# A change to a kernel

A Trainium2 kernel in raw Bass. Each change is traced through the code before it is run; then its result is given, and at the end why.

## The inputs

From the reference program:

~~~python
D_MODEL = 1024
BATCH = 1
SEQ = 512
DEPTH = 1
CHUNK = 64
Q_BLOCK = 128
EPS = 1e-6
NEG_INF = -1e30
N_ATTN_HEADS = 8
HEAD_DIM = D_MODEL // (2 * N_ATTN_HEADS)
V_HEAD_DIM = 2 * HEAD_DIM
QK_WIDTH = N_ATTN_HEADS * 2 * HEAD_DIM
ATTN_WIDTH = N_ATTN_HEADS * V_HEAD_DIM
D_RNN = (5 * D_MODEL) // 4
RNN_BLOCK = 64
N_RNN_BLOCKS = D_RNN // RNN_BLOCK
CONV_WIDTH = 4
RG_C = 8.0
N_BRANCH = 2
IN_SPLITS = (QK_WIDTH, 2 * QK_WIDTH, 2 * QK_WIDTH + ATTN_WIDTH,
             2 * QK_WIDTH + ATTN_WIDTH + D_RNN, 2 * QK_WIDTH + ATTN_WIDTH + 2 * D_RNN)
IN_COLS = 2 * QK_WIDTH + ATTN_WIDTH + 2 * D_RNN + N_BRANCH * D_MODEL
PEER_HEADS = 8
PEER_N_KEYS = 128
PEER_N_EXPERTS = PEER_N_KEYS ** 2
PEER_QDIM = 256
PEER_HALF = PEER_QDIM // 2
PEER_TOPK = 16
PEER_BLOCK = 128
MEM_LEN = 256
HEAD_DIM_2 = 64
ATTN_WIDTH_2 = D_MODEL // 2
N_Q_HEADS = ATTN_WIDTH_2 // HEAD_DIM_2
N_KV_HEADS = N_Q_HEADS // 4
Q_PER_KV = N_Q_HEADS // N_KV_HEADS
WINDOW = 128
BLOCK = 128
def setup_inputs(seed=0):
    out = dict(first_inputs(seed))
    for name, value in second_inputs(seed + 1).items():
        if name != "x":
            out[name + "_2"] = value
    return out
def setup_inputs(seed=0):
    import zlib
    import numpy as np
    out = dict(_drawn_inputs(seed))
    spreads = {}
    factors = {'b_gate': 4.836,
     'q_norm_g': 3.118,
     'k_norm_g': 2.879,
     'lambda_k2': 5.692,
     'subln_g': 2.781,
     'b_rg_a': 8.0,
     'b_rg_x': 8.0,
     'g_ffn1_2': 2.948,
     'g_mix_2': 3.229,
     'g_q_2': 8.0,
     'g_k_2': 8.0,
     'sinks_2': 200.0,
     'b_dw_2': 17.972,
     'g_conv_ln_2': 17.658,
     'b_conv_ln_2': 44.163,
     'g_mem_2': 8.0,
     'g_mq_2': 8.0,
     'g_mk_2': 8.0,
     'g_ffn2_2': 3.291}
    for name, (base, spread) in spreads.items():
        noise = np.random.default_rng([zlib.crc32(name.encode()), seed]).standard_normal(out[name].shape)
        drawn = base * np.exp(spread * noise) if base else spread * noise
        out[name] = jnp.asarray(drawn.astype(out[name].dtype))
    for name, factor in factors.items():
        out[name] = (out[name] * factor).astype(out[name].dtype)
    return out
~~~

## The kernel

This version passes the check below. Parts that the changes do not touch are left out, as marked.

~~~python
from contextlib import ExitStack
import concourse.bass as bass
from concourse import mybir
F32 = mybir.dt.float32
F32R = mybir.dt.float32r
BF16 = mybir.dt.bfloat16
U32 = mybir.dt.uint32
I32 = mybir.dt.int32
ALU = mybir.AluOpType
ACT = mybir.ActivationFunctionType
AX_X = mybir.AxisListType.X
T = 512
# ... lines 13 to 30 left out
NP = _cols()
# ... lines 32 to 55 left out
    for step in peer_order():
# ... lines 57 to 63 left out
        for half in range(2):
# ... lines 65 to 79 left out
    def __init__(self, sem, step=1):
        self.sem, self.step, self.n, self.at = sem, step, 0, {}
    def up(self, *names):
        self.n += self.step
        for name in names:
            self.at[name] = self.n
        return self.sem
class Blank:
    def then_inc(self, sem, n):
        return self
# ... lines 90 to 95 left out
class Waits:
    def __init__(self, eng, units):
        self.eng, self.seen, self.units, self.j = eng, {}, units, 0
    def wait_ge(self, signal, name):
        counting = not self.eng
        v = name if isinstance(name, int) else signal.at.get(name, 0) if counting else signal.at[name]
        if v > self.seen.get(id(signal), 0) and not counting:
            self.seen[id(signal)] = v
            self.eng.wait_ge(signal.sem, v)
    def unit(self, name, i):
        j = self.j
        assert self.units[j][:2] == (name, i), (self.units[j], name, i)
        self.j += 1
        return j
def f(ap):
    return ap.bitcast(F32)
def attention_order():
    out, ready, past, o_wait = [], {}, {"scores": -1, "values": -1}, []
    def proj():
        for h in range(8):
            out.append(("q0", h))
            yield
            out.append(("q1", h))
            while past["scores"] < h - 2:
                yield
            out.append(("qraw", h))
            yield
            out.append(("k0", h))
            yield
            out.append(("k1", h))
            yield
            ors = tuple(o_wait)
            o_wait.clear()
            out.append(("v0", h))
            yield
            out.append(("v1", h, ors))
            ready[h] = 1
            yield
            while past["values"] < h - 2:
                yield
            out.append(("vraw", h, ors))
            yield
            out.append(("rows", h))
            ready[h] = 2
            yield
# ... lines 141 to 147 stand in the diff
        if 1 <= n <= 32:
            out.append(("weigh", n - 1))
        next(side, None)
        if n < 32:
            while ready.get(n // 4, 0) < 1:
                next(side)
            out.append(("scores", n))
# ... lines 155 to 160 stand in the diff
                next(side)
            out.append(("values", n - 2))
            if (n - 2) % 4 == 3:
                past["values"] = h
# ... lines 165 to 171 stand in the diff
    def u(n):
        nonlocal s
        for _ in range(min(n, 1024 - s)):
            out.append(("u", s))
            s += 1
# ... lines 177 to 180 left out
    for n, step in enumerate((("top", 0, 0), ("top", 0, 1), ("cand", 0), ("best", 0), ("pick", 0, 0), ("pick", 0, 1), ("share", 0))):
        out.append(step + ((0, 2),))
        u((4, 4, 8, 8, 4, 4, 8)[n])
    for h in range(8):
        bs = (0 if h else 2, 4)
        for c in range(2):
            if h < 7:
                out.append(("pq", h + 1, c))
# ... lines 189 to 205 stand in the diff
        out.append(("rows", q))
    for q in range(16):
        if q + 3 < 16:
            out.append(("rows", q + 3))
# ... lines 210 to 220 left out
def mixer_unit(step, late=False):
    what, at = step[0], 1 if late else 0
    if what in ("v2", "u0", "ug0"):
        return "w_in2", {"v2": 5, "u0": 6, "ug0": 8}[what], 1024
    if what == "proj" and step[2] == at:
# ... lines 226 to 229 left out
    if what == "early" and step[2] == at:
        return "w_out2", step[1], 1024
    return None
def mixer_order():
    out, queries, mem, projected, held, rows = [], {0}, set(), set(), set(), set()
    bank = {("q", 0): (1, None), ("qs", 0): (1, ("q", 0)), ("qt", 0): (1, ("qs", 0))}
    before = {0: "kt", 1: ("qt", 0), 4: "ug0"}
    past, turn = {"scores": -1, "taps": 0}, [0]
    def take(x):
# ... lines 239 to 244 left out
        bank[x] = (b, before[b])
        before[b] = x
# ... lines 247 to 249 left out
    def fill():
        for x in (("q", 1), "u1", "ug1", ("q", 2), 0, ("q", 3), 1, ("q", 4), 2, ("q", 5), 3):
# ... lines 252 to 257 left out
            while not take(x):
                yield
            for p in range(3):
                out.append(("proj", x, p))
# ... lines 262 to 271 left out
        while 3 not in rows or 5 not in queries:
            yield
        for m in range(3):
            while m == 2 and "cs2" not in bank or not take(("o2", m)):
                yield
            for p in range(2):
                out.append(("early", m, p))
                yield
        while ("cparts",) not in out:
            yield
# ... lines 282 to 287 stand in the diff
                yield
# ... lines 289 to 294 stand in the diff
            done(("qs", i))
            yield
            out.append(("qscale", i))
            yield
            if i < 4:
                while not take(("qt", i)):
# ... lines 301 to 305 left out
                yield
# ... lines 307 to 313 stand in the diff
                done(("ms", c))
                yield
                while not take(("mr", c)):
# ... lines 317 to 323 left out
        while past["taps"] < 3 or ("cj", 29) not in out:
# ... lines 325 to 327 left out
        while not take("cs1"):
# ... lines 329 to 334 left out
        while not take("cs2"):
# ... lines 336 to 345 left out
    taps = iter([("c0",)] + [("cj", j) for j in range(30)])
    def tap():
        step = next(taps, None)
# ... lines 349 to 354 stand in the diff
    for n in range(26):
        if n < 24:
            i = n // 4
            while i not in queries or (i > 3 and i - 4 not in mem):
# ... lines 359 to 371 left out
        for row in late:
            out.append(("low", row))
            rows.add(row)
# ... lines 375 to 382 left out
    for step in taps:
# ... lines 384 to 386 left out
    for g in (side, beside):
        for _ in g:
            pass
    return out, bank
def build(nc, a, out):
    with ExitStack() as ctx:
        signals = []
        def signal(name, step=1):
            signals.append(Signal(ctx.enter_context(nc.semaphore(name)), step))
            return signals[-1]
# ... lines 397 to 404 left out
        NRAW, NW = 5, 5
        raw_t, _ = at("raw", NRAW * 1024, F32)
        whl_t, _ = at("whl", NW * 2048, F32R)
        X_t, _ = at("X", 4096, F32)
        H_t, h_off = at("H", 8192, F32R)
        GA_t, _ = at("GA", 8192, F32, offset=h_off)
        S_t, s_off = at("S", 16384, F32R)
        ST_t, _ = at("ST", 16384, F32, offset=s_off)
        scr_t, scr_off = at("scr", 10 * 512, F32)
        scr_r, _ = at("scr_r", 10 * 512, F32R, offset=scr_off)
        pad_t, pad_off = at("pad", 2 * 544, F32)
        pad_r, _ = at("pad_r", 2 * 544, F32R, offset=pad_off)
        place_t, _ = at("place", 512, I32, offset=pad_off)
        cst_t, _ = at("cst", NC_, F32)
        prm_t, _ = at("prm", NP, F32)
        cos_t, _ = at("rope", 1024, F32)
        idb_t, _ = at("idb", 128, BF16, size=2)
        m2b_t, _ = at("m2b", 256, BF16, size=2)
        m1b_t, _ = at("m1b", 64, BF16, size=2)
        sm_t, _ = at("sm", 256, F32)
        su_t, _ = at("su", 256, U32)
        assert pos[0] <= nc.sbuf_usable_end
        pb = ctx.enter_context(nc.psum_tensor("pb", [128, 4096], F32))
        bank = [pb[:, 512 * i:512 * i + 512] for i in range(8)]
# ... lines 429 to 435 left out
        ident, ones, blk, iota = cst(C_ID, 128), cst(C_ONE, 128), cst(C_BLK, 128), cst(C_IOTA, 128)
        perm, invf, eps, eps2, hpi = cst(C_PERM, 128), cst(C_INVF, 1), cst(C_EPS, 1), cst(C_EPS2, 1), cst(C_HPI, 1)
        def cut(ap, n, w=512):
            return [ap[:, w * k:w * k + w] for k in range(n)]
        X = cut(X_t, 8)
# ... lines 441 to 443 left out
        ST = ST_t[:, :]
        units = unit_order()
        unit_at = {u[:2]: j for j, u in enumerate(units)}
# ... lines 447 to 456 left out
        prod, act, dve, pool = signal("pe_products"), signal("act_results"), signal("dve_results"), signal("pool_results")
        w_hi, w_lo = signal("weight_high_parts"), signal("weight_low_parts")
        w_in = [signal(f"weights_landed{i}", 16) for i in range(NRAW)]
        x_in = [signal(f"x_landed{i}", 16) for i in range(4)]
        cst_in, prm_in, lam_in = signal("constants_landed", 16), signal("parameters_landed", 16), signal("lambdas_landed", 16)
        pos_in, mem_in = signal("positions_landed", 16), [signal(f"memory_landed{i}", 16) for i in range(4)]
        gate_out = [signal(f"gate_stored{i}", 16) for i in range(3)]
        gate_in = [signal(f"gate_landed{i}", 16) for i in range(4)]
        spilled = [signal(f"acts_stored{i}", 16) for i in range(3)]
        zeroed = signal("table_of_weights_cleared", 16)
        put_in = [signal(f"shares_added{i}", 16) for i in range(3)]
        tail_in, picked = signal("last_tokens_lists_landed", 16), signal("last_tokens_acts_landed", 16)
        row_in = [signal(f"rows_of_second_table_landed{i}", 16) for i in range(4)]
        gd_in = [signal(f"first_weights_landed{i}", 16) for i in range(4)]
        g_out = [signal(f"shares_stored{i}", 16) for i in range(2)]
        ga_in = [signal(f"acts_and_weights_landed{i}", 16) for i in range(4)]
        x_out = signal("result_stored", 16)
# ... lines 474 to 480 left out
        oh, ol, ohf, olf = cut(S_t, 8), cut(S_t[:, 4096:8192], 8), cut(ST_t, 8), cut(ST_t[:, 4096:8192], 8)
# ... lines 482 to 488 left out
        gh, gl, first_q = oh, ol, (sum_sq, one_sq)
        o_root = [scr[8]] * 7 + [scr[7]]
# ... lines 491 to 528 left out
        yh, yl, yhf, ylf = cut(S_t, 8), cut(S_t[:, 4096:8192], 8), cut(ST_t, 8), cut(ST_t[:, 4096:8192], 8)
# ... lines 530 to 569 left out
        def tensor(eng, e):
# ... lines 571 to 575 left out
            def linear(j, o, hh, hl, ready, done, ks=range(8), kk=8, n=T, start=True, stop=True):
                q.wait_ge(w_lo, j + 1)
                for k in ks:
                    q.wait_ge(dve, ready[k])
                    c = slice(128 * k, 128 * k + 128)
                    last = triple(o[:, 0:n], whi(j)[:, c], wlo(j)[:, c], hh[k], hl[k],
                                  start and k == 0, stop and k == kk - 1)
                if k == kk - 1:
                    last.then_inc(prod.up(("w", j), done), 1)
# ... lines 585 to 595 left out
            def sum_of(tag):
                q.wait_ge(pool, ("sq", tag))
                e.matmul(bank[7], ones, sum_sq, start=True, stop=True, skip_group_check=True).then_inc(
# ... lines 599 to 629 left out
            def recurrence():
# ... lines 631 to 661 left out
                begun = [q.unit("w_brr", 2 * m + 1) for m in range(3)]
# ... lines 663 to 670 left out
            def first_attention():
                for step in attention:
# ... lines 673 to 679 left out
                    elif what == "k0":
                        if h:
                            q.wait_ge(act, ("gate_raw", h - 1))
# ... lines 683 to 686 left out
                    elif what == "k1":
                        q.wait_ge(act, ("q_sq", h))
                        e.matmul(bank[0], blk, qkf[h % 2][0], start=True, stop=True, skip_group_check=True).then_inc(
                            prod.up(("qs", h)), 1)
                        linear(jk, bank[1], Hh, Hl, h1, ("k", h), range(4, 8))
                    elif what == "v0":
# ... lines 693 to 696 left out
                        e.matmul(bank[1], blk, qkf[h % 2][2], start=True, stop=True, skip_group_check=True).then_inc(
                            prod.up(("ks", h)), 1)
                        linear(jv, bank[0], Hh, Hl, h1, None, range(2, 5))
                    elif what == "v1":
                        before = ("k_ln", h)
                        for o in step[2]:
                            q.wait_ge(act, before)
                            q.wait_ge(act, ("o_sq", o))
                            e.matmul(bank[1], ones, ohf[o], start=True, stop=True, skip_group_check=True).then_inc(
                                prod.up(("os", o)), 1)
                            before = ("o_ln", o)
                        linear(jv, bank[0], Hh, Hl, h1, ("v", h), range(5, 8))
                    elif what == "rows":
# ... lines 710 to 713 left out
                        last.then_inc(prod.up(("rows", h)), 1)
                    elif what == "g0":
                        q.wait_ge(act, ("k_ln", h))
                        q.wait_ge(act, before)
                        jg = q.unit("w_in", 44 + h)
                        linear(jg, bank[1], Hh, Hl, h1, None, range(4))
                    elif what == "g1":
                        linear(jg, bank[1], Hh, Hl, h1, ("gate", h), range(4, 8))
                    elif what == "scores":
# ... lines 723 to 725 left out
                        if n > 1:
                            q.wait_ge(act, ("exp", n - 2))
# ... lines 728 to 733 left out
                        for x, y, start in ((q_h, k_h, True), (q_h, k_l, False), (q_l, k_h, False)):
                            for c, b in enumerate(b2):
                                r = slice(64 * c, 64 * c + 64)
                                e.matmul(b[:, 0:keys], x[r, t], y[r, 0:keys], start=start, stop=False, skip_group_check=True)
                        for b in b2:
                            last = e.matmul(b[:, keys - 64:keys], idb_t[:, :], m1b_t[:, :], start=False, stop=True,
                                            skip_group_check=True)
# ... lines 741 to 752 left out
                    elif what == "values":
# ... lines 754 to 756 left out
                        if qb == 0:
                            q.wait_ge(act, ("o_sq", h - 1) if h else ("x_sig", 9))
                        for k in range(qb + 1):
                            c = slice(128 * k, 128 * k + 128)
                            last = triple(obank[:, 128 * qb:128 * qb + 128], vv[h % 2][0][:, c], vv[h % 2][1][:, c],
# ... lines 762 to 781 stand in the diff
                    elif m == 1:
                        q.wait_ge(act, before_out)
                    else:
                        q.wait_ge(dve, ("x", "1", m - 2))
                    linear(q.unit("w_out", m), bank[m % 2], mh, ml, [("merged", k) for k in range(8)], ("out", m))
            before_out = ("o_ln", 7)
            def experts():
                q.wait_ge(act, ("o_sq", 7))
                h2 = [("h", "2", k) for k in range(8)]
                ju = None
                for step in choice:
                    what = step[0]
                    if what == "u":
# ... lines 795 to 801 left out
                        linear(ju, bank[i % 2], Hh, Hl, h2, ("u", i), (k,))
                    elif what == "pq":
                        h, c = step[1:]
                        n = 2 * h + c
# ... lines 806 to 812 stand in the diff
                            q.wait_ge(dve, ("pq", n - 2))
                            linear(j, bank[pq_bank[c]], Hh, Hl, h2, ("pq", n))
                    elif what == "sk":
# ... lines 816 to 820 left out
                        q.wait_ge(dve, ("top", n - 2) if n > 1 else ("bra", 7))
# ... lines 822 to 833 left out
                    elif what == "g":
# ... lines 835 to 839 left out
                        last = e.matmul(bank[gbank[n % 4]][:, c], hot2[n % 4][:, c], hot1[n % 4][:, c], start=True, stop=True,
                                        skip_group_check=True)
                        if k % 4 == 3:
                            last.then_inc(prod.up(("g", n)), 1)
                for g in range(16):
                    w = wac[g % 2]
                    for half in range(2):
                        for p in range(4):
                            j = q.unit("pv", (2 * g + half) * 4 + p)
                            q.wait_ge(w_lo, j + 1)
                            q.wait_ge(dve, ("wact", g, p))
                            for i in range(2):
                                for d in range(4):
                                    m = 4 * half + d
# ... lines 854 to 863 left out
                                    if (g, p, i) == (15, 3, 1):
                                        q.wait_ge(dve, ("tail", 63))
# ... lines 866 to 906 left out
            def mixer():
# ... lines 908 to 919 left out
                def empty(x):
                    b, before = mixbank[x]
                    if before:
                        q.wait_ge(*mixed_out(before))
                    return bank[b]
                jx = {}
                for step in mixing:
# ... lines 927 to 930 left out
                    elif what == "u0":
                        q.wait_ge(act, ("mk_sq", 1))
                        linear(q.unit("w_in2", 6), bank[3], Hh, Hl, hx, ("u2", 0))
                    elif what == "ug0":
                        q.wait_ge(act, ("mv_raw", 0))
                        linear(q.unit("w_in2", 8), bank[4], Hh, Hl, hx, ("ug2", 0))
                    elif what == "kroot":
                        q.wait_ge(act, "k2_sq")
                        e.matmul(bank[0], blk, khf, start=True, stop=True, skip_group_check=True).then_inc(prod.up("ks2"), 1)
                    elif what == "kturn":
                        q.wait_ge(act, "k2_ln")
                        q.wait_ge(dve, "k2_scaled")
                        e.matmul(bank[0], perm, klf, start=True, stop=True, skip_group_check=True).then_inc(
# ... lines 944 to 950 left out
                    elif what == "proj":
# ... lines 952 to 956 left out
                        linear(jx[x], bank[mixbank[x][0]], Hh, Hl, hx, done, (range(3), range(3, 6), range(6, 8))[p])
# ... lines 958 to 971 left out
                    elif what == "early":
                        m, p = step[1:]
                        if p == 0:
# ... lines 975 to 981 stand in the diff
                        q.wait_ge(act, ("mq_sq", i))
                        e.matmul(b, blk, qdf[i % 2][0], start=True, stop=True, skip_group_check=True).then_inc(
                            prod.up(("mqs", i)), 1)
                    elif what == "qturn":
                        i = step[1]
                        b = empty(("qt", i))
                        q.wait_ge(dve, ("mq_scaled", i))
                        e.matmul(b, perm, qdf[i % 2][1], start=True, stop=True, skip_group_check=True).then_inc(
                            prod.up(("mqt", i)), 1)
                    elif what == "mroot":
# ... lines 992 to 994 left out
                        e.matmul(b[:, 0:256], blk, mkhf[c], start=True, stop=True, skip_group_check=True).then_inc(
# ... lines 996 to 1004 left out
                    elif what == "csum1":
                        b = empty("cs1")
                        q.wait_ge(dve, ("cv", 29))
                        e.matmul(b, ones, ylf[4], start=True, stop=False, skip_group_check=True)
                        q.wait_ge(act, "c_raw")
                        e.matmul(b, ones, ylf[5], start=False, stop=True, skip_group_check=True).then_inc(
                            prod.up("csum1"), 1)
                    elif what == "csum2":
                        b = empty("cs2")
                        q.wait_ge(act, ("c_sq", 1))
                        e.matmul(b, ones, yhf[4], start=True, stop=False, skip_group_check=True)
                        e.matmul(b, ones, yhf[5], start=False, stop=True, skip_group_check=True).then_inc(
                            prod.up("csum2"), 1)
                    elif what == "scores":
                        n = step[1]
                        i, qb = n // 4, n % 4
                        first, _, key = mix_from(n)
# ... lines 1022 to 1032 left out
                        for x, y in ((0, k_h), (0, k_l), (1, k_h)):
                            for c in range(2):
                                r = slice(64 * c, 64 * c + 64)
                                last = e.matmul(both[:, c, first:256], qd[i % 2][x][r, t], y[r, k], start=x == 0 and y is k_h,
                                                stop=x == 1 and i > 3, skip_group_check=True)
                        for c in range(2) if i < 4 else ():
                            last = e.matmul(both[:, c, first:256], idb_t[:, :], m2b_t[:, first:256], start=False, stop=True,
                                            skip_group_check=True)
# ... lines 1041 to 1050 left out
                    elif what == "values":
                        n = step[1]
                        first, _, key = mix_from(n)
# ... lines 1054 to 1065 left out
                for m in range(8):
                    b, before = out_bank[m]
# ... lines 1068 to 1074 stand in the diff
            experts()
            ffn("3")
            mixer()
            ffn("5")
        def scalar(eng, e):
# ... lines 1080 to 1090 left out
            def copy(o, x):
                return e.activation(o, x, ACT.Copy)
            def split(upto):
                while hi_done[0] < min(upto, len(units)):
# ... lines 1095 to 1101 left out
            def root(name, src, r, width, sum_of, gain=1.0, bias=None):
                ln, rs = name
                q.wait_ge(prod, sum_of)
                run(ACT.Ln, r, src, scale=gain / width, bias=eps if bias is None else bias).then_inc(act.up(ln), 1)
                q.wait_ge(act, act.n)
                run(ACT.Exp, r, r, scale=-0.5).then_inc(act.up(rs), 1)
# ... lines 1108 to 1110 left out
            def norm(tag, sq, r, b, hi, mid=lambda: None, free=()):
                mid()
                root((("ln", tag), ("rstd", tag)), b, r, D, ("sums", tag))
# ... lines 1114 to 1205 left out
                        weights("w_brr", 2 * m)
                    weights("w_brr", 2 * m + 1)
# ... lines 1208 to 1214 stand in the diff
                        q.wait_ge(prod, ("q", h))
# ... lines 1216 to 1218 left out
                    elif what == "k1":
                        q.wait_ge(dve, ("q", h - 1) if h else ("m", 7))
                        root((("q_ln", h), ("q_r", h)), bank[0], scr[6], 64, ("qs", h))
# ... lines 1222 to 1224 left out
                    elif what == "v0":
# ... lines 1226 to 1229 left out
                        root((("k_ln", h), ("k_r", h)), bank[1], scr[7], 64, ("ks", h))
                        q.wait_ge(dve, ("k_scaled", h))
                        copy(qk[i][2], qkf[i][3]).then_inc(act.up(("k_hi", h)), 1)
                    elif what == "v1":
                        for o in step[2]:
                            q.wait_ge(dve, ("o", o - 1) if o else 0)
                            root((("o_ln", o), ("o_r", o)), bank[1], o_root[o], 128, ("os", o), 1.0 / 0.64, eps2)
                    elif what == "vraw":
# ... lines 1238 to 1241 left out
                        for o in step[2]:
                            q.wait_ge(dve, ("o_scaled", o))
                            copy(oh[o], olf[o]).then_inc(act.up(("o_hi", o)), 1)
                    elif what == "rows":
                        q.wait_ge(prod, ("rows", h))
                        copy(vv[i][0], bank[0]).then_inc(act.up(("v_hi", h)), 1)
                    elif what == "g1":
# ... lines 1249 to 1251 left out
                        copy(scr[9], bank[1]).then_inc(act.up(("gate_raw", h)), 1)
                    elif what == "scores":
# ... lines 1254 to 1264 left out
                        last.then_inc(act.up(("exp", n)), 1)
# ... lines 1266 to 1272 left out
                    elif what == "values" and step[1] % 4 == 3:
                        h = step[1] // 4
                        q.wait_ge(prod, ("values", step[1]))
# ... lines 1276 to 1287 stand in the diff
                    q.wait_ge(gate_in[m % 4], ("gate", 8 + m))
                    run(ACT.Sigmoid, s, s, bias=prm("b_gate", m)).then_inc(act.up(("agate", m)), 1)
                    weights("w_bra", m)
# ... lines 1291 to 1298 left out
            def experts():
                norm("2", scr, scr[8], bank[7], Hh, lambda: split(unit_at["w_pq", 0] + NW - 1))
# ... lines 1301 to 1392 left out
            def mixer():
# ... lines 1394 to 1407 left out
                for step in mixing:
                    what = step[0]
                    unit = mixer_unit(step)
                    if unit and step[:2] == ("early", 2):
# ... lines 1412 to 1418 left out
                    elif what == "kroot":
                        root(("k2_ln", "k2_r"), bank[0], scr[7], 64, "ks2")
# ... lines 1421 to 1442 left out
                    elif what == "qraw":
# ... lines 1444 to 1448 left out
                        copy(qdf[i % 2][1], b)
# ... lines 1450 to 1456 stand in the diff
                        q.wait_ge(dve, ("mq_turned", i) if i < 4 else ("mq_scaled", i))
# ... lines 1458 to 1464 stand in the diff
                        q.wait_ge(prod, ("mr", c))
                        copy(mvh[c], bank[mixbank["mr", c][0]][:, 0:256]).then_inc(act.up(("mv_hi", c)), 1)
                        q.wait_ge(dve, ("mk_scaled", c))
# ... lines 1468 to 1475 left out
                    elif what == "csum2":
                        root(("c_ln", "c_r"), bank[mixbank["cs2"][0]], scr[6], 256, "csum2")
                    elif what == "cscale":
# ... lines 1479 to 1481 left out
                        for c in range(2):
                            q.wait_ge(act, ("c_silu", c))
                            copy(yh[4 + c], ylf[4 + c]).then_inc(act.up(("y_hi", 4 + c)), 1)
                    elif what == "soft":
                        n = step[1]
                        first, end, _ = mix_from(n)
# ... lines 1488 to 1502 left out
                    elif what == "mixed":
# ... lines 1504 to 1508 left out
                        if n % 4 == 3:
                            q.wait_ge(act, ("mixed", n))
                            copy(yh[row], ylf[row]).then_inc(act.up(("y_hi", row)), 1)
# ... lines 1512 to 1523 left out
        def vector(eng, e):
            q, lo_done = Waits(eng, units), [0]
            def then(inst, *names):
                inst.then_inc(dve.up(*names), 1)
                q.wait_ge(dve, dve.n)
            def tt(o, x, y, op):
                return e.tensor_tensor(o, x, y, op)
# ... lines 1531 to 1670 left out
            def scaled_o(heads):
                for o in heads:
                    q.wait_ge(act, ("o_r", o))
                    stt(olf[o], olf[o], prm("subln_g"), o_root[o], ALU.mult, ALU.mult).then_inc(dve.up(("o_scaled", o)), 1)
                    q.wait_ge(act, ("o_hi", o))
                    tt(ol[o], olf[o], f(oh[o]), ALU.subtract).then_inc(dve.up(("o", o)), 1)
# ... lines 1677 to 1683 left out
                    then(stt(mx, mx, 0.125, sink, ALU.mult, ALU.max))
                    ts(nm, mx, -1.0, ALU.mult).then_inc(dve.up(("mmax", n)), 1)
# ... lines 1686 to 1692 stand in the diff
                        q.wait_ge(act, ("q_r", h))
                        stt(qkf[i][1], qkf[i][1], prm("q_norm_g"), scr[6], ALU.mult, ALU.mult).then_inc(dve.up(("q_scaled", h)), 1)
# ... lines 1695 to 1701 left out
                    elif what == "vraw":
                        scaled_o(step[2])
                    elif what == "rows":
# ... lines 1705 to 1710 left out
                    elif what == "weigh":
# ... lines 1712 to 1715 left out
                        q.wait_ge(act, ("exp", n))
# ... lines 1717 to 1720 left out
                    elif what == "turn":
                        n = step[1]
                        keys = 128 * (n % 4 + 1)
                        q.wait_ge(act, ("turn_hi", n))
# ... lines 1725 to 1738 stand in the diff
                for m in range(8):
                    weights("w_out", m)
# ... lines 1741 to 1757 left out
            def experts():
                norm("2", X, gains("norm2_g"), scr, scr[8], Hh, Hl)
                q.wait_ge(prod, ("out", 7))
                for step in choice:
# ... lines 1762 to 1842 left out
                    elif what == "rows":
                        n = step[1]
                        if n == 4:
                            q.wait_ge(tail_in, "lists")
# ... lines 1847 to 1857 left out
                for g in range(16):
                    for half in range(2):
                        for p in range(4):
                            weights("pv", (2 * g + half) * 4 + p)
                            if half == 0 and g < 15:
# ... lines 1863 to 1869 stand in the diff
                            tt(X[m][:, t], X[m][:, t], bank[m][:, t], ALU.add).then_inc(dve.up(("pv", g, m)), 1)
                            if g == 15 and m > 4:
                                gained("3", m - 1, "g_ffn1_2", Hh, Hl, ("h", "3", m - 1))
                gained("3", 7, "g_ffn1_2", Hh, Hl, ("h", "3", 7))
            def tail(j):
                if j == -1:
                    q.wait_ge(picked, ("pick", 63))
                    then(tt(tail_w, share_t, act_t, ALU.mult))
                elif 0 <= j < 64:
                    w = tail_w[:, j:j + 1]
                    q.wait_ge(row_in[j % 4], ("row", j))
                    if j == 0:
                        ts(tail_sum, tail_row[0], w, ALU.mult).then_inc(dve.up(("tail", 0)), 1)
                    else:
                        q.wait_ge(dve, ("tail", j - 1))
                        stt(tail_sum, tail_row[j % 4], w, tail_sum, ALU.mult, ALU.add).then_inc(dve.up(("tail", j)), 1)
# ... lines 1886 to 1896 left out
            def ffn(tag):
                f_ = "1" if tag == "3" else "2"
                beside = before_mixer() if tag == "3" else iter(())
                for gi in range(4):
# ... lines 1901 to 1914 left out
                    if gi:
                        for m in range(8):
# ... lines 1917 to 1920 left out
                            if gi > 1:
                                next(beside, None)
# ... lines 1923 to 1941 left out
            def mixer():
# ... lines 1943 to 1951 left out
                for step in mixing:
# ... lines 1953 to 2027 left out
                    elif what == "cparts":
                        for c in range(2):
                            q.wait_ge(act, ("y_hi", 4 + c))
                            tt(yl[4 + c], ylf[4 + c], f(yh[4 + c]), ALU.subtract).then_inc(dve.up(("y", 4 + c)), 1)
                    elif what == "soft":
                        n = step[1]
                        first, end, _ = mix_from(n)
# ... lines 2035 to 2057 left out
                    elif what == "low":
                        row = step[1] if step[1] < 4 else step[1] + 2
                        q.wait_ge(act, ("y_hi", row))
                        tt(yl[row], ylf[row], f(yh[row]), ALU.subtract).then_inc(dve.up(("y", row)), 1)
                for m in range(8):
                    if m > 2:
                        weights("w_out2", m)
                    q.wait_ge(prod, ("out2", m))
# ... lines 2066 to 2070 left out
            def by_position(x, s, b, turned, sin_done, done, before=None):
                q.wait_ge(prod, turned)
                if before:
                    q.wait_ge(dve, before)
# ... lines 2075 to 2085 left out
        def gpsimd(eng, e):
# ... lines 2087 to 2116 left out
            q.wait_ge(tail_in, "lists")
            q.wait_ge(dve, "experts")
# ... lines 2119 to 2124 stand in the diff
            q.wait_ge(prod, "over")
            for j in range(64):
                if j > 3:
                    q.wait_ge(dve, ("tail", j - 4))
                e.indirect_dma_start(tail_row[j % 4], None, a["pv_rows"],
# ... lines 2130 to 2137 left out
        def sync(eng, e):
            q, loaded = Waits(eng, units), [0]
            def load(upto):
                while loaded[0] < min(upto, len(units)):
# ... lines 2142 to 2195 left out
            def first_attention():
                for step in attention:
# ... lines 2198 to 2202 left out
                    elif what == "g1":
                        q.wait_ge(act, ("gate_raw", h))
# ... lines 2205 to 2319 left out
        def _(eng):
            sync(eng, eng)
        @block.scalar
        def _(eng):
            scalar(eng, eng)
        @block.vector
        def _(eng):
            vector(eng, eng)
        @block.gpsimd
        def _(eng):
            gpsimd(eng, eng)
        @block.tensor
        def _(eng):
# ... lines 2333 to 2362 left out
    d["w_bra"] = tiles(z["w_br_attn"][0])
# ... lines 2364 to 2437 left out
~~~

## The check

Each version is built for the chip and then run in the instruction-level simulator with its race detector on. The run must end, and the outputs must be finite and agree with the reference within bounds. A version can fail by a data race, a semaphore race, a deadlock, NaN or inf, wrong values, a read of memory that it has not written, or a refusal by the build. The simulator fills memory that was never written with NaN and refuses most reads of bytes that still belong to an earlier tile. The race detector takes semaphore waits and drains, with what follows from them, as order. Queue order serves between TensorE's matmuls and transposes, except in the row-tile case below; on another engine it does not order a compute instruction's write after an earlier compute instruction's read, whatever the distance. It also counts as data races, when nothing orders them, two engines on one PSUM bank and 32-partition quadrant, reads included; two matmuls from different row tiles of one tiling mode into one bank and quadrant; and two Pool instructions in which different Q7 cores both read or both write the same 16 partitions, the cores being counted from each operand's start partition. A wait on an engine's compute instruction covers its earlier compute instructions. Most reads of SBUF or PSUM bytes last written under another tensor's name are refused, padding included.

## Change 1, to the kernel above

~~~diff
--- before.py
+++ after.py
@@ -141,7 +141,14 @@
             out.append(("g0", h))
             yield
             out.append(("g1", h))
-    side = proj()
+        while 6 not in o_wait:
+            yield
+        yield
+        out.append(("last", 6))
+    side, begun = proj(), iter([(m, ks) for m in range(3) for ks in ((0, 3), (3, 6))] + [(m, (6, 7)) for m in range(3)])
+    def begin(n):
+        for _ in range(n):
+            out.append(("begin",) + next(begun))
     for n in range(34):
         if n >= 2:
             out.append(("turn", n - 2))
@@ -155,6 +162,8 @@
             if n % 4 == 3:
                 past["scores"] = n // 4
         next(side, None)
+        if n > 30:
+            begin(n - 30 if n < 33 else 1)
         if n >= 2:
             h = (n - 2) // 4
             while ready[h] < 2:
@@ -165,7 +174,9 @@
                 o_wait.append(h)
     for _ in side:
         pass
-    out.append(("last", tuple(o_wait)))
+    begin(2)
+    out.append(("last", 7))
+    begin(3)
     return out
 def peer_order():
     out, s = [], 0
@@ -189,17 +200,17 @@
             out.append(("top", h, c, bs))
             if h < 7:
                 out.append(("lo", h + 1, c))
-            u(8 + 8 * c)
+            u(8 + 8 * c if h else 8)
         for c, step in enumerate(("cand", "best")):
             out.append((step, h, bs))
             if h < 7:
                 out.append(("sk", h + 1, c))
-            u(8)
+            u(8 if h else 8 * c)
         for c in range(2):
             out.append(("pick", h, c, bs))
-            u(8)
+            u(8 if h else 8 * c)
         out.append(("share", h, bs))
-        u(8)
+        u(24 if h == 7 else 8 if h else 0)
     out.append(("over",))
     u(8)
     for q in range(3):
@@ -282,6 +293,11 @@
         for m in range(3):
             out.append(("early", m, 2))
             yield
+        while 4 not in rows:
+            yield
+        for m in range(3):
+            out.append(("early", m, 3))
+            yield
     def chain():
         for i in range(1, 6):
             while ("q", i) not in projected or past["scores"] < i - 2:
@@ -289,6 +305,8 @@
             out.append(("qraw", i))
             done(("q", i))
             yield
+            if i in (2, 3):
+                yield
             while not take(("qs", i)):
                 yield
             out.append(("qroot", i))
@@ -307,7 +325,7 @@
             out.append(("qparts", i))
             queries.add(i)
             yield
-            for c in range(2) if i == 1 else ():
+            for c in (i - 2,) if i in (2, 3) else ():
                 while not take(("ms", c)):
                     yield
                 out.append(("mroot", c))
@@ -349,6 +367,7 @@
         if step:
             out.append(step)
     side, beside, late = fill(), chain(), []
+    next(side)
     def more():
         next(side, None)
         next(beside, None)
@@ -762,20 +781,22 @@
                                           dts[n % 2][0][:, c], dts[n % 2][1][:, c], k == 0, k == qb)
                         last.then_inc(prod.up(("values", n)), 1)
                     elif what == "last":
-                        before = ("gate_raw", 7)
-                        for o in step[1]:
-                            q.wait_ge(act, before)
-                            q.wait_ge(act, ("o_sq", o))
-                            e.matmul(bank[1], ones, ohf[o], start=True, stop=True, skip_group_check=True).then_inc(
-                                prod.up(("os", o)), 1)
-                            before = ("o_ln", o)
+                        q.wait_ge(act, ("gate_raw", 7) if h == 6 else ("o_ln", 6))
+                        q.wait_ge(act, ("o_sq", h))
+                        e.matmul(bank[1], ones, ohf[h], start=True, stop=True, skip_group_check=True).then_inc(
+                            prod.up(("os", h)), 1)
+                    elif what == "begin":
+                        m, ks = step[1:]
+                        if ks[0] == 0:
+                            q.unit("w_bra", m)
+                            q.wait_ge(act, ("exp", 30) if m < 2 else ("exp", 31))
+                        linear(unit_at["w_bra", m], bank[2 + m], oh, ol, [("o", k) for k in range(8)], None, range(*ks))
             def merge():
                 for m in range(8):
-                    if m < 2:
-                        q.wait_ge(act, ("exp", 30))
-                    else:
-                        q.wait_ge(dve, ("bra", m - 2))
-                    linear(q.unit("w_bra", m), bank[2 + m % 2], oh, ol, [("o", h) for h in range(8)], ("bra", m))
+                    if m > 2:
+                        q.wait_ge(dve, ("bra", m - 3))
+                    linear(q.unit("w_bra", m) if m > 2 else unit_at["w_bra", m], bank[2 + m % 3], oh, ol,
+                           [("o", h) for h in range(8)], ("bra", m), range(8) if m > 2 else range(7, 8))
                 for m in range(8):
                     if m == 0:
                         q.wait_ge(dve, ("v", 7))
@@ -806,7 +827,7 @@
                         j = q.unit("w_pq", n)
                         if n == 0:
                             q.unit("w_pq", 1)
-                            q.wait_ge(dve, ("bra", 6))
+                            q.wait_ge(dve, ("bra", 7))
                             q.wait_ge(dve, ("turned", 31))
                             two(j, (bank[pq_bank[0]], bank[pq_bank[1]]), gh, gl, [("g", "2", k) for k in range(8)], (("pq", 0), ("pq", 1)), "2")
                         else:
@@ -975,7 +996,7 @@
                             jx["out", m] = q.unit("w_out2", m)
                             empty(("o2", m))
                         linear(jx["out", m], bank[mixbank["o2", m][0]], yh, yl, [("y", k) for k in range(8)], None,
-                               range(2 * p, 2 * p + 2))
+                               range(2 * p, 2 * p + 2 - p // 3))
                     elif what == "qroot":
                         i = step[1]
                         b = empty(("qs", i))
@@ -1068,7 +1089,7 @@
                     if before:
                         q.wait_ge(*before)
                     j = jx["out", m] if m < 3 else q.unit("w_out2", m)
-                    linear(j, bank[b], yh, yl, [("y", k) for k in range(8)], ("out2", m), range(6, 8) if m < 3 else range(8))
+                    linear(j, bank[b], yh, yl, [("y", k) for k in range(8)], ("out2", m), range(7, 8) if m < 3 else range(8))
             recurrence()
             first_attention()
             merge()
@@ -1208,7 +1229,7 @@
             def first_attention():
                 for step in attention:
                     what, h = step[0], step[1]
-                    i = h % 2 if what != "last" else 0
+                    i = h % 2
                     if what in ("q0", "k0", "v0", "g0"):
                         weights("w_in", {"q0": 0, "k0": 8, "v0": 16, "g0": 44}[what] + h)
                     if what == "qraw":
@@ -1276,12 +1297,10 @@
                         copy(olf[h], obank)
                         run(ACT.Square, ohf[h], obank).then_inc(act.up(("o_sq", h)), 1)
                     elif what == "last":
-                        for o in step[1]:
-                            q.wait_ge(dve, ("o", 5))
-                            root((("o_ln", o), ("o_r", o)), bank[1], o_root[o], 128, ("os", o), 1.0 / 0.64, eps2)
-                        for o in step[1]:
-                            q.wait_ge(dve, ("o_scaled", o))
-                            copy(oh[o], olf[o]).then_inc(act.up(("o_hi", o)), 1)
+                        q.wait_ge(dve, ("o", 5))
+                        root((("o_ln", h), ("o_r", h)), bank[1], o_root[h], 128, ("os", h), 1.0 / 0.64, eps2)
+                        q.wait_ge(dve, ("o_scaled", h))
+                        copy(oh[h], olf[h]).then_inc(act.up(("o_hi", h)), 1)
             def merge():
                 for m in range(8):
                     s = scr[m % 4]
@@ -1450,7 +1469,7 @@
                         run(ACT.Square, qdf[i % 2][0], b).then_inc(act.up(("mq_sq", i)), 1)
                     elif what == "qroot":
                         i = step[1]
-                        q.wait_ge(dve, ("mk_scaled", 1) if i == 2 else ("mq_scaled", i - 1) if i else ("h", "4", 7))
+                        q.wait_ge(dve, ("mk_scaled", i - 3) if i in (3, 4) else ("mq_scaled", i - 1) if i else ("h", "4", 7))
                         root((("mq_ln", i), ("mq_r", i)), bank[mixbank["qs", i][0]], scr[8], 64, ("mqs", i))
                     elif what == "qparts":
                         i = step[1]
@@ -1458,7 +1477,7 @@
                         copy(qd[i % 2][0], qdf[i % 2][1]).then_inc(act.up(("mq_hi", i)), 1)
                     elif what == "mroot":
                         c = step[1]
-                        q.wait_ge(dve, ("mk_scaled", 0) if c else ("mq_scaled", 1))
+                        q.wait_ge(dve, ("mq_scaled", 2 + c))
                         root((("mk_ln", c), ("mk_r", c)), bank[mixbank["ms", c][0]][:, 0:256], scr[8][:, 0:256], 64, ("ms", c))
                     elif what == "mparts":
                         c = step[1]
@@ -1686,7 +1705,7 @@
             def first_attention():
                 for step in attention:
                     what, h = step[0], step[1]
-                    i = h % 2 if what != "last" else 0
+                    i = h % 2
                     if what in ("q0", "k0", "v0", "g0"):
                         weights("w_in", {"q0": 0, "k0": 8, "v0": 16, "g0": 44}[what] + h)
                     if what == "k1":
@@ -1725,14 +1744,14 @@
                         tt(dts[n % 2][1][:, 0:keys], tbank[:, 0:keys], f(dts[n % 2][0][:, 0:keys]), ALU.subtract).then_inc(
                             dve.up(("turned", n)), 1)
                     elif what == "last":
-                        scaled_o(step[1])
+                        scaled_o((h,))
             def merge():
                 for m in range(8):
                     s = scr[m % 4]
                     weights("w_bra", m)
                     q.wait_ge(act, ("agate", m))
                     q.wait_ge(prod, ("bra", m))
-                    then(tt(s, bank[2 + m % 2], s, ALU.mult), ("bra", m))
+                    then(tt(s, bank[2 + m % 3], s, ALU.mult), ("bra", m))
                     tt(s, s, X[m], ALU.add).then_inc(dve.up(("sum", m)), 1)
                     q.wait_ge(act, ("merged_hi", m))
                     tt(ml[m], s, f(mh[m]), ALU.subtract).then_inc(dve.up(("merged", m)), 1)
@@ -1863,7 +1882,7 @@
                                 acts(g + 1, (p,))
                             elif half and g == 15:
                                 gained("3", p, "g_ffn1_2", Hh, Hl, ("h", "3", p))
-                            tail(8 * g + 4 * half + p - 32)
+                            tail(8 * g + 4 * half + p - 40)
                         for d in range(4):
                             m, t = 4 * half + d, slice(0, TD if g < 15 else T)
                             q.wait_ge(prod, ("pv", g, m))
@@ -2119,6 +2138,8 @@
             for i in range(3):
                 q.wait_ge(spilled[(125 + i) % 3], ("act", 125 + i))
             for j in range(64):
+                if j > 1:
+                    q.wait_ge(picked, ("pick", j - 2))
                 e.indirect_dma_start(act_t[:, j:j + 1], None, a_rows,
                                      bass.IndirectOffsetOnAxis(ap=picks[:, j:j + 1], axis=0)).then_inc(
                     picked.up(("pick", j)), 16)
~~~

### Trace

1. The hunks, in order:
 - `attention_order`: one `("last", 6)` from `proj`, nine `("begin", m, ks)` steps, `("last", 7)`.
 - `peer_order`: fewer `u` steps for head 0, more for head 7.
 - `mixer_order`: `early` part 3; an extra yield for i in 2, 3; `mroot` moved to i = 2 and 3; `next(side)` before the loop.
 - TensorE: `last` per head on bank 1; `begin` on banks 2, 3, 4; `merge` on `bank[2 + m % 3]`; `w_pq` waits `("bra", 7)`; `early` and `out2` ranges.
 - ScalarE: `last` per head; the `mq` and `mk` root waits.
 - VectorE: `last` per head, `bank[2 + m % 3]`, tail offset 40.
 - GpSimd: a wait on `picked` inside the loop of 64 gathers.

2. Is `begin` exhausted exactly? The iterator holds 6 + 3 = 9 entries. The loop takes 1 at n = 31, 2 at n = 32 and 1 at n = 33. Then come `begin(2)`, making 6, `("last", 7)`, and `begin(3)`, making 9. The three (6, 7) entries follow `last 7`; each waits only `("o", 6)`. No `StopIteration` arises.

3. Can `("last", 6)` appear too early? `o_wait` receives 6 when n - 2 = 27, so n = 29. `proj` then passes its `while` and one further yield. If it lags, `for _ in side` flushes it before `last 7`. PE waits `("gate_raw", 7)` and `("o_sq", 6)` before writing bank 1. For head 7 it waits `("o_ln", 6)`, which is the ScalarE read of that bank. Bank 1 is ordered.

4. `o_root` is `scr[8]` for head 6 and `scr[7]` for head 7. ScalarE waits `("o", 5)`, closing the last use of `scr[8]` by head 5; head 7 takes another row. `scaled_o((h,))` waits `("o_r", h)` and then `("o_hi", h)`, and ScalarE supplies `o_hi` after `o_scaled`. This pair does not cycle. The index `i = h % 2` is safe, as `step[1]` is now an int for every kind of step.

5. Accumulation: for m = 0, `linear` runs k 0..2, 3..5, 6 and, in `merge`, `range(7, 8)`. `start` is true only at k = 0 and `stop` only at k = 7, where `prod.up(("w", j), done)` fires. All eight k occur once. Unit calls: `q.unit("w_bra", m)` at `ks[0] == 0` for 0, 1, 2, then in `merge` for m > 2, so the order is 0..7.

6. Banks: m = 0, 1 wait `("exp", 30)` and m = 2 waits `("exp", 31)` before writing 2, 3 and 4. m = 3 returns to bank 2 after `("bra", 0)`, whose reader is `then(tt(s, bank[2 + m % 3], ...))`. m = 7 sits in bank 3 after `("bra", 4)`. The `w_pq` wait on `("bra", 7)` covers all earlier reads. The score-to-bank map is left out, so its agreement with `exp` is not checked here.

7. Could early `begin` starve? It waits `w_lo` for `w_bra` 0 at n = 31, while VectorE's visible `weights("w_bra", m)` stands in `merge`. How far ahead that helper splits is left out, so no cycle can be shown from the printed lines.

8. `peer_order`: head 0 gives 8 + 8 in the `top` loop, 0 + 8 in `cand`/`best`, 0 + 8 in `pick` and 0 at `share`, 32 in all instead of 64. Head 7 gives 24 + 16 + 16 + 24 = 80. `u` caps itself at 1024 - s. The final flush lines are left out; the net shift is 16 steps.

9. Mixer: part 3 gives `range(6, 7)`, which needs `("y", 6)`. Row 4 maps to `step[1] + 2` = 6, and the generator waits for 4 in `rows`. The end uses `range(7, 8)`, so k 0..7 each occur once.

10. Sharing of `scr[8]` among mixer roots: qroot 2 waits `mq_scaled 1`, mroot 0 waits `mq_scaled 2`, qroot 3 waits `mk_scaled 0`, mroot 1 waits `mq_scaled 3`, qroot 4 waits `mk_scaled 1`. Each root follows the reader of the previous one, with qroot 5 on `mq_scaled 4`. The chain is complete.

11. Tail: the index is 8g + 4half + p - 40. It is -1 at (4, 1, 3), 0 at (5, 0, 0) and 63 at (12, 1, 3). PE waits `("tail", 63)` at (15, 3, 1), later than that. `tail(-1)` waits `("pick", 63)`, value 64 × 16 = 1024, which needs every increment.

12. GpSimd: `picked` is one signal of step 16, `signal("last_tokens_acts_landed", 16)`. Gather j raises it by `picked.up(("pick", j))`, so `("pick", j)` stands for 16(j + 1). Trips: j = 0 and j = 1 issue without a wait. At j = 2 the wait is for 16, with gathers 0 and 1 both in flight. At j = 3 it is for 32, with gather 2 also issued. At j = 63 it is for 62 × 16 = 992 while gathers 61 and 62 may be outstanding.

13. Does value 16 name gather 0? The total can reach 16 from gather 0 alone, from gather 1 alone, or from parts of both. The Trainium skill's DMA page states that engines finish independently, that a wait can pass on a later DMA's early completions when two in flight share a semaphore, and that each in-flight slot needs its own. Can queue order close it? Both gathers are issued from GpSimd, but the same page says that two DMAs through one engine and queue are not ordered in their writes. No wait stands between gather 0 and gather 1.

14. Was this present before? The only wait shown on `picked` was for 1024, which all 64 increments must meet, so it was unambiguous. The comparable row gathers rotate over `row_in[j % 4]`, and gather j waits `("tail", j - 4)`, so each of those semaphores has one transfer outstanding. The new wait has no such rotation.

15. Does the weak wait cause a data race? Each gather writes its own column `act_t[:, j:j + 1]`, and the reader waits for 1024. The data remain ordered; the fault is the wait itself.

16. Ranking: the ambiguous wait on `picked` holds on every schedule, since gathers 0 and 1 are always issued without order before the wait for 16. The banks and roots that could be followed close; the weight-split depth stays unseen and possible only. The forecast is a semaphore race at the `picked` wait, with some chance that the detector treats gathers of one queue as completing in order.

Verdict before the run: it fails with a semaphore race (chance of passing: 17 in 100).

### Result

The version failed with a semaphore race.

~~~text
SemaphoreRace: Pool (I-11847) waits for semaphore $138 last_tokens_acts_landed >= 16, which can be met by Pool (I-11841) (incremented it to 16) and also by Pool (I-11844) (incremented it to 32): on hardware the wait may pass after either.
~~~

## Trying a fix

Step 13 names the fault: Pool's wait I-11847 on `picked` for 16 is gather 2's wait for `("pick", 0)`, while I-11841 and I-11844 are gathers 0 and 1, both in flight. Two alternating semaphores keep two gathers outstanding; `tail(-1)` must then wait for both totals.

~~~diff
--- before.py
+++ after.py
@@ -485,5 +485,5 @@
         zeroed = signal("table_of_weights_cleared", 16)
         put_in = [signal(f"shares_added{i}", 16) for i in range(3)]
-        tail_in, picked = signal("last_tokens_lists_landed", 16), signal("last_tokens_acts_landed", 16)
+        tail_in, picked = signal("last_tokens_lists_landed", 16), [signal(f"last_tokens_acts_landed{i}", 16) for i in range(2)]
         row_in = [signal(f"rows_of_second_table_landed{i}", 16) for i in range(4)]
         gd_in = [signal(f"first_weights_landed{i}", 16) for i in range(4)]
@@ -1893,5 +1893,6 @@
             def tail(j):
                 if j == -1:
-                    q.wait_ge(picked, ("pick", 63))
+                    q.wait_ge(picked[0], ("pick", 62))
+                    q.wait_ge(picked[1], ("pick", 63))
                     then(tt(tail_w, share_t, act_t, ALU.mult))
                 elif 0 <= j < 64:
@@ -2140,8 +2141,8 @@
             for j in range(64):
                 if j > 1:
-                    q.wait_ge(picked, ("pick", j - 2))
+                    q.wait_ge(picked[j % 2], ("pick", j - 2))
                 e.indirect_dma_start(act_t[:, j:j + 1], None, a_rows,
                                      bass.IndirectOffsetOnAxis(ap=picks[:, j:j + 1], axis=0)).then_inc(
-                    picked.up(("pick", j)), 16)
+                    picked[j % 2].up(("pick", j)), 16)
             q.wait_ge(prod, "over")
             for j in range(64):
~~~

Gather j now waits for gather j - 2 on that gather's own semaphore, so each counts one transfer in flight. VectorE waits for 512 on both, which all 64 increments together must supply. One more semaphore is taken; the message's number 138 leaves likely room below 256. A left-out use of `picked` would break the build, and the mixer's changed order, which runs later, may hide another fault. A pass is the likelier outcome. Chance of passing: 85 in 100.

The patched version passed the check.

The pass confirms that two alternating semaphores remove the ambiguous wait, and it was not shown on a chip. The patch cures the fault: at most two gathers stay in flight, as the added wait meant, at the price of one more semaphore. No other printed place needs mending. The room for semaphores and the lack of a left-out use of `picked` were guesses that the build bore out. No hunk was tested alone.

## Why change 1 failed

With two DMAs in flight on one semaphore and neither ordered after the other's completion, an intermediate count names neither; the Trainium skill's DMA page and the message agree. Before the change `picked` was awaited only for its full total. On a chip the wait could really pass early, but by the code it guards no bytes: each gather fills its own column of `act_t`. An early pass only loosens a throttle that the earlier kernel lacked.

The trace in hindsight. The forecast of the trace was right, and by the real cause. Steps 12 and 13 decided it.

Step 2 is inexact in "each waits only `("o", 6)`": `linear` also asks for `w_lo`, and `Waits` drops values already seen. The earlier `begin` entries have met `w_lo`, so the first (6, 7) entry can emit only the wait for `("o", 6)`, and the second and third emit no wait. The recounted numbers hold: nine `begin` entries, 32 and 80 `u` steps, tail points (4, 1, 3), (5, 0, 0) and (12, 1, 3), values 992 and 1024.

Steps 6, 7 and 8 left the score banks, the weight-split depth and the final flush open, on left-out lines. The result settles step 16's doubt about the detector. The patched version's pass shows no failure from those three in the simulator.

To carry over. When a throttle is added to a run of DMAs that share one semaphore, check each wait for an intermediate count: every increment that it does not count must be ordered after the wait, or after the increments that it counts. A throttle that leaves two unordered DMAs in flight, with a wait that counts only one of them, fails this on one semaphore and passes on two that alternate, even where a wait for the full total on one was sound.
